# A change to a kernel

A Trainium2 kernel in raw Bass. Each change is traced through the code before it is run; then its result is given, and at the end why.

## The inputs

From the reference program:

~~~python
D_MODEL = 2048
BATCH = 1
SEQ = 256
DEPTH = 2
SSM_GROUP = 16
SSM_STATE = 64
SSM_GROUPS = D_MODEL // SSM_GROUP
HEAD_DIM = 128
N_HEADS = D_MODEL // HEAD_DIM
D_FF = 11 * D_MODEL // 4
CONV_WIDTH = 3
BLOCK_Q = 128
N_A_LAYERS = max(1, DEPTH // 2)
N_B_LAYERS = DEPTH - N_A_LAYERS
N_MOD = 6
NORM_EPS = 1e-6
STEP_MIN = 1e-3
STEP_MAX = 1e-1
FORGET_BIAS_MEAN = 3.0
kernel_name = "yoco_s5_fox_convffn_adaln"
~~~

The reference program's inputs, by name, type and shape:

~~~text
x: float32 [1, 256, 2048]
c: float32 [1, 2048]
mod_w: float32 [2, 2048, 12288]
mod_b: float32 [2, 12288]
norm_mix_g: float32 [2, 2048]
norm_ffn_g: float32 [2, 2048]
ssm_w_in: float32 [1, 2048, 2048]
ssm_log_step: float32 [1, 128]
ssm_a_re: float32 [1, 128, 64]
ssm_a_im: float32 [1, 128, 64]
ssm_b_re: float32 [1, 128, 64, 16]
ssm_b_im: float32 [1, 128, 64, 16]
ssm_c_re: float32 [1, 128, 16, 64]
ssm_c_im: float32 [1, 128, 16, 64]
ssm_d: float32 [1, 128, 16]
ssm_glu_w: float32 [1, 2048, 2048]
ssm_glu_b: float32 [1, 2048]
ssm_w_out: float32 [1, 2048, 2048]
kv_mod_w: float32 [2048, 4096]
kv_mod_b: float32 [4096]
kv_norm_g: float32 [2048]
kv_w: float32 [2048, 4112]
forget_b: float32 [16]
attn_w_q: float32 [1, 2048, 2048]
attn_w_out: float32 [1, 2048, 2048]
ffn_w_up: float32 [2, 2048, 11264]
ffn_conv_w: float32 [2, 3, 11264]
ffn_conv_b: float32 [2, 11264]
ffn_w_down: float32 [2, 5632, 2048]
final_norm_g: float32 [2048]
~~~

## The kernel

This version passes the check below. Parts that the changes do not touch are left out, as marked.

~~~python
from contextlib import ExitStack
import concourse.bass as bass
from concourse import mybir
F32 = mybir.dt.float32
F32R = mybir.dt.float32r
ALU = mybir.AluOpType
ACT = mybir.ActivationFunctionType
AX_X = mybir.AxisListType.X
P = 128
D = 2048
S = 256
KT = D // P
TB = S // P
FF = 11 * D // 4
FT = FF // P
HEADS = 16
GROUPS, STATE, GW = 128, 64, 16
# ... lines 18 to 21 left out
ROUND = 12582912.0
TWO_PI_1 = 6.28125
# ... lines 24 to 30 stand in the diff
GU = KT // UK
DU = FT // UK
SH_M0, SC_M0, G_M0, SH_F0, SC_F0, G_F0, SH_KV, SC_KV, SH_M1, SC_M1, G_M1, SH_F1, SC_F1, G_F1 = range(14)
U_IN = 0
U_GLU = U_IN + 2 * GU
U_OUT = U_GLU + 2 * GU
U_UP0 = U_OUT + 2 * GU
U_DOWN0 = U_UP0 + 11 * GU
U_K = U_DOWN0 + 2 * DU
U_V = U_K + 2 * GU
U_Q = U_V + 2 * GU
U_AO = U_Q + 2 * GU
U_UP1 = U_AO + 2 * GU
U_DOWN1 = U_UP1 + 11 * GU
U_END = U_DOWN1 + 2 * DU
XG = KT
XD0 = XG + 2 * GU + KT
XD1 = XD0 + 2 * DU + 3 * KT
# ... lines 49 to 59 stand in the diff
            emit(i * step, j)
def trunk(nc, x, c, mod_w, mod_b, norm_mix_g, norm_ffn_g, ssm_w_in, ssm_log_step, ssm_a_re, ssm_a_im,
# ... lines 62 to 65 left out
    with ctx:
        top = [16512]
        def sb(name, shape, dt=F32, at=None):
            n = 2 if dt == mybir.dt.bfloat16 else 4
            for d in shape[1:]:
                n *= d
            if at is None:
                at = top[0]
                top[0] += (n + 31) // 32 * 32
# ... lines 75 to 83 stand in the diff
        h = sb("h", [P, 2, KT, S], F32R)
        big_at = top[0]
        big = sb("big", [P, 3, KT, S])
        acc_at = top[0]
        mod_acc = sb("mod_acc", [P, D])
        ones = sb("ones", [P, P])
# ... lines 90 to 96 left out
        cT = sb("cT", [P, KT])
        half_pi = sb("half_pi", [P, 1])
        eps = sb("eps", [P, 1])
        scr_at = top[0]
# ... lines 101 to 103 left out
        def gain(n, kt=None):
            return gains[:, n * KT:(n + 1) * KT] if kt is None else gains[:, n * KT + kt:n * KT + kt + 1]
        u_t = big[:, 0]
# ... lines 107 to 109 left out
        ffg = sb("ffg", [P, 48, S], at=big_at)
# ... lines 111 to 122 left out
        prod = sb("prod", [P, 4, 2, S], at=scr_at)
        yb = sb("yb", [P, 2, S], at=scr_at + 8192)
# ... lines 125 to 130 stand in the diff
        fc = sb("fc", [P, 4, S], at=scr_at + 1536)
        fw_raw = sb("fw_raw", [P, KT, HEADS], at=scr_at + 5632)
# ... lines 133 to 135 left out
        att = sb("att", [P, 4, 384], at=scr_at + 5632)
        att_t = sb("att_t", [P, 2, 384], at=scr_at + 5632 + 6144)
# ... lines 138 to 144 stand in the diff
        x_loaded, nat_loaded, ab_loaded, bc_loaded, fw_loaded = (
            sem("x_loaded"), sem("nat_loaded"), sem("ab_loaded"), sem("bc_loaded"), sem("fw_loaded"))
        consts, silu_done, rest_loaded, b_loaded, c_loaded = (
            sem("consts"), sem("silu_done"), sem("rest_loaded"), sem("b_loaded"), sem("c_loaded"))
        prep_red, gs_done, fc_zero, iota_done, zhi_done, zlo_done, x_out, copied, f_act = (
            sem("prep_red"), sem("gs_done"), sem("fc_zero"), sem("iota_done"), sem("zhi_done"), sem("zlo_done"), sem("x_out"), sem("copied"), sem("f_act"))
        turned, turned_out = sem("turned"), sem("turned_out")
        prep_act, prep_dve, bar_done = sem("prep_act"), sem("prep_dve"), sem("bar_done")
# ... lines 153 to 159 stand in the diff
        s_sg, s_zg = sem("s_sg"), sem("s_zg")
        conv_act, conv_1, conv_2, silu_c, ffg_done = (
            sem("conv_act"), sem("conv_1"), sem("conv_2"), sem("silu_c"), sem("ffg_done"))
        fw_split, f_sum, f_evac, f_turn, f_step, f_cum, sel_done, mask_done = (
            sem(n) for n in ("fw_split", "f_sum", "f_evac", "f_turn", "f_step", "f_cum", "sel_done", "mask_done"))
        a_s, a_masked, a_max, a_neg, a_exp, a_rec, a_p, a_t, a_tc, a_o, a_ohi, a_olo = (
            sem(f"a_{n}") for n in ("s", "masked", "max", "neg", "exp", "rec", "p", "t", "tc", "o", "ohi", "olo"))
        o_scaled, o_turned, o_copied, stored = sem("o_scaled"), sem("o_turned"), sem("o_copied"), sem("stored")
        block = ctx.enter_context(nc.Block())
        def rows(w):
            return w.rearrange("(t p) n -> p t n", p=P)
        w_in_v, glu_v, w_out_v = rows(ssm_w_in[0]), rows(ssm_glu_w[0]), rows(ssm_w_out[0])
# ... lines 172 to 174 left out
        mod_v = [rows(mod_w[0]), rows(kv_mod_w), rows(mod_w[1])]
        def mod_section(s):
            return (0, s) if s < SH_KV else (1, s - SH_KV) if s < SH_M1 else (2, s - SH_M1)
# ... lines 178 to 191 stand in the diff
            def load_pair(wv, col, base, s=None):
                for g in range(2):
                    def one(k, j):
                        load_w(lambda r: wv[:, bass.ds(k * UK + (j * UK + r), 1), col + UC * g:col + UC * (g + 1)], base + GU * g + j, k)
                        if s is not None:
                            load_m(s, GU * g + j, k)
# ... lines 198 to 204 left out
            def load_down(layer, base, sections=None):
                for g in range(2):
                    def one(k, j, m):
                        load_w(lambda r: down_v[layer][:, bass.ds(k * UK + (j * UK + r), 1), UC * g:UC * (g + 1)], base + DU * g + j, k)
                        if m:
                            load_m(sections[g], j, k)
# ... lines 211 to 233 stand in the diff
                load_up(0, i + 1, U_UP0 + 16, i * 16, s=(SH_KV, i))
            with sp.Fori(0, 2) as i:
# ... lines 236 to 251 left out
        N_BATCH = 30
        @block.gpsimd
        def _(pool):
# ... lines 255 to 287 left out
            pool.wait_ge(turned_out, N_BATCH)
            s5(0)
            with pool.Fori(1, 8) as m:
# ... lines 291 to 296 stand in the diff
            pool.wait_ge(ffg_done, 11)
            pool.memset(fc[:, :, :], 0.0).then_inc(fc_zero, 1)
# ... lines 299 to 312 left out
        def _(act):
# ... lines 314 to 366 left out
                    turn_out(B_CT + 4 * n + b, c_t[:, n, 4 * b:4 * b + 4].rearrange("p t s -> p (t s)"), scale=(1.0, -1.0)[n])
            for n in range(2):
# ... lines 369 to 382 stand in the diff
                act.wait_ge(mod_ready, shift + 1)
                def one(k, j):
                    act.wait_ge(scaled, k + (KT * n + j + 1))
# ... lines 386 to 399 stand in the diff
                def f(g):
                    act.wait_ge(w_used, base + GU * (g + 1))
                    src = psum[:, 4 * g:4 * g + 4]
                    if len(dst(g).shape) == 4:
# ... lines 404 to 413 stand in the diff
                ge(act, s_prod, m * 8 + 2 * (q - 1))
                act.wait_ge(s_r, m * 4 + (q + 1))
# ... lines 416 to 420 left out
            def s5(m):
# ... lines 422 to 424 left out
                act.activation(u_t[:, bass.ds(m * 2, 2)], yb[:, :], ACT.Gelu_apprx_tanh).then_inc(s_g, 1)
            s5(0)
# ... lines 427 to 439 stand in the diff
                        t = 4 * b + j
                        act.activation(big[:, 1, 8 * g + t], psum[:, 4 * g + t // 2, S * (t % 2):S * (t % 2 + 1)], ACT.Sigmoid,
                                       bias=gain(GLUB, 8 * g + t)).then_inc(s_sg, 1)
                for b in range(2):
# ... lines 444 to 453 stand in the diff
                    act.wait_ge(w_used, g * GU + (up_base + GU))
                    for t in range(8):
                        tile = g * 4 + (t if t < 4 else t - 4 + FT)
                        a = act.activation(conv[:, t], psum[:, bank + t // 2, S * (t % 2):S * (t % 2 + 1)], ACT.Identity,
# ... lines 458 to 492 stand in the diff
            plain_pair(U_K, copy_out(U_K, 2, lambda g: big[:, 0, 8 * g:8 * g + 8].rearrange("p (b t) s -> p b (t s)", b=4)))
            plain_pair(U_V, copy_out(U_V, 4, lambda g: v_nat[:, :, UC * g:UC * g + UC].rearrange("p t (b n) -> p t b n", b=2)))
# ... lines 495 to 502 left out
            def heads(i):
# ... lines 504 to 509 left out
                for e in range(4):
                    act.wait_ge(a_t, i * 4 + (e + 1))
                    ge(act, a_o, i * 4 + (e - 1))
                    act.activation(att_t[:, e % 2], psum[:, 4 + e % 2, 0:384], ACT.Copy).then_inc(a_tc, 1)
# ... lines 514 to 516 left out
            def out_hi(i, e):
                act.wait_ge(a_o, i * 4 + (e + 1))
                act.activation(h[:, 0, bass.ds(i * 4 + e, 1)], psum[:, 6 + e % 2, 0:S].unsqueeze(1), ACT.Copy).then_inc(a_ohi, 1)
# ... lines 520 to 529 stand in the diff
        @block.vector
# ... lines 531 to 548 stand in the diff
                dve.tensor_tensor(modT[:, bass.ds(sdyn + s, 1)], psum[:, bank, 0:KT].unsqueeze(1),
# ... lines 550 to 567 stand in the diff
            mod_add(SH_M0, 1)
            RE, IM, DRE, DIM, MAG, TURN, SIN, COS, K1, K2, FR, FI = range(12)
            seen = [0]
            def pd(ins):
                ins.then_inc(prep_dve, 1)
# ... lines 573 to 623 left out
            for n, (a, b, op) in enumerate(((0, 1, ALU.subtract), (1, 0, ALU.add))):
                if n:
                    dve.wait_ge(bar_done, 4)
                dve.tensor_tensor(b_tmp[:, 0], b_raw[:, a], f_r, ALU.mult).then_inc(bar_done, 1)
                dve.tensor_tensor(b_tmp[:, 1], b_raw[:, b], f_i, ALU.mult).then_inc(bar_done, 1)
# ... lines 629 to 631 left out
                    dve.tensor_tensor(b_bar[r, n, :, g, :], b_tmp[r, 0], b_tmp[r, 1], op).then_inc(bar_done, 1)
                mod_add(SH_M0, 6 + n)
# ... lines 634 to 643 stand in the diff
                if sums is not None:
                    i, bank = sums
# ... lines 646 to 658 left out
                def scale_x(k, j):
                    dve.scalar_tensor_tensor(out=buf[:, bass.ds(k + j, 1)], in0=xT[:, bass.ds(k + j, 1)], scalar=gain_of(k + j),
                                             in1=rstd[:, :].unsqueeze(1), op0=ALU.mult, op1=ALU.mult).then_inc(scaled, 1)
                def rest(k, j):
                    dve.wait_ge(xhi_done, k + (XN[n] + j + 1))
                    dve.scalar_tensor_tensor(out=h[:, 1, bass.ds(k + j, 1)], in0=buf[:, bass.ds(k + j, 1)],
                                             scalar=modT[:, shift, bass.ds(k + j, 1)], in1=h[:, 0, bass.ds(k + j, 1)].bitcast(F32),
                                             op0=ALU.add, op1=ALU.subtract).then_inc(xlo_done, 1)
# ... lines 667 to 686 stand in the diff
                    dve.wait_ge(w_used, base + units * (g + 1))
                    dve.wait_ge(mod_ready, section + 1)
                    for t in range(8):
# ... lines 690 to 700 stand in the diff
                dve.wait_ge(s_v, m * 4 + (q + 1))
# ... lines 702 to 750 left out
            with dve.Fori(1, 8) as m:
                s5(m)
# ... lines 753 to 759 stand in the diff
                    dve.wait_ge(s_sg, t + 4)
                    dve.tensor_tensor(big[:, 1, t:t + 4], big[:, 1, t:t + 4], big[:, 0, t:t + 4], ALU.mult).then_inc(s_zg, 1)
                for b in range(2):
# ... lines 763 to 784 stand in the diff
                norm(n, sq, scale, shift, NF0 + layer, sums)
                def taps(g, bank):
                    for b in range(4):
                        dve.wait_ge(conv_act, g * 4 + (4 * gbase + b + 1))
                        for lag, tap, done in ((1, 1, conv_1), (2, 0, conv_2)):
                            if lag == 2:
                                dve.wait_ge(conv_1, g * 4 + (4 * gbase + b + 1))
                            for t in (2 * b, 2 * b + 1):
                                tile = g * 4 + (t if t < 4 else t - 4 + FT)
                                c0 = S * (t % 2)
                                ins = dve.scalar_tensor_tensor(
                                    out=conv[:, t, lag:], in0=psum[:, bank + b, c0:c0 + S - lag],
                                    scalar=convT[:, layer, tap, bass.ds(tile, 1)], in1=conv[:, t, lag:], op0=ALU.mult, op1=ALU.add)
# ... lines 798 to 836 stand in the diff
            pair(U_K, none, SC_F1)
            pair(U_V, none, G_F1)
            dve.wait_ge(f_sum, 1)
            dve.tensor_copy(f_nat[:, :, :], psum[:, 0, 0:TB * HEADS].rearrange("p (t n) -> p t n", t=TB)).then_inc(f_evac, 1)
            dve.wait_ge(f_turn, 1)
            dve.wait_ge(fc_zero, 1)
            dve.tensor_scalar(fc[0:HEADS, 0], psum[0:HEADS, 1, 0:S], fb[:, :], None, ALU.add).then_inc(f_step, 1)
# ... lines 844 to 855 left out
            def heads(i):
# ... lines 857 to 864 left out
                for e in range(4):
# ... lines 866 to 868 left out
                    for tb, (c0, c1) in enumerate(((0, P), (P, 3 * P))):
                        ins = dve.tensor_scalar(att[:, e, c0:c1], att[:, e, c0:c1], stat[:, 2, e, tb:tb + 1], None, ALU.mult)
                    ins.then_inc(a_p, 1)
                for e in range(4):
                    dve.wait_ge(a_ohi, i * 4 + (e + 1))
                    hd = bass.ds(i * 4 + e, 1)
                    dve.tensor_tensor(h[:, 1, hd], psum[:, 6 + e % 2, 0:S].unsqueeze(1), h[:, 0, hd].bitcast(F32),
                                      ALU.subtract).then_inc(a_olo, 1)
            dve.wait_ge(mask_done, 3)
            heads(0)
# ... lines 879 to 885 stand in the diff
            mm = lambda out, a, b, start=False: pe.matmul(out, a, b, start=start, stop=False, skip_group_check=True)
            def turn(b, blocks, ready=None):
                if ready is not None:
                    pe.wait_ge(*ready)
                ge(pe, turned_out, b - 7)
                c0 = 0
                for src in blocks:
                    n = src.shape[0]
                    ins = pe.transpose(psum[0:src.shape[1], b % 8, c0:c0 + n], src, ident[0:n, 0:n])
                    c0 += n
                ins.then_inc(turned, 1)
            def mod_sum(s, bank, sdyn=0):
                pe.wait_ge(mod_used, sdyn * KT + KT * (s + 1))
                for kt in range(KT):
                    ins = mm(psum[:, bank, kt:kt + 1], mod_acc[:, P * kt:P * (kt + 1)], ones[:, 0:1], kt == 0)
# ... lines 901 to 916 left out
                                            for i in range(4)], (bar_done, 4 * n + 4))
# ... lines 918 to 934 stand in the diff
                        c0 = k * UC + P * t
                        wh, wl = w_hi[:, sl, c0:c0 + P], w_lo[:, sl, c0:c0 + P]
                        acc = psum[:, bank + t // 2, S * (t % 2):S * (t % 2 + 1)]
                        mm(acc, wh, x_hi, first and k == 0 and t % 2 == 0)
# ... lines 939 to 964 stand in the diff
                b = 4 + 2 * (q % 2)
                ge(pe, s_rotm, m * 4 + (q - 1))
                n = m * 2 + q // 2
                for part in range(2):
                    for e in range(2):
                        r = slice(32 * (2 * (q % 2) + e), 32 * (2 * (q % 2) + e) + 32)
                        ins = mm(psum[:, b + e, S * part:S * (part + 1)], b_t[r, part, n], u_t[r, n], part == 0)
                ins.then_inc(s_bu, 1)
            def outputs(m, q):
# ... lines 974 to 976 left out
                for half in range(2):
                    pe.wait_ge(s_prod, m * 8 + (2 * q + half + 1))
                    for e in range(2):
                        r = slice(32 * (2 * (q % 2) + e), 32 * (2 * (q % 2) + e) + 32)
                        for i in range(2):
                            ins = mm(psum[r, q // 2, 0:S], c_t[:, half, n, r], prod[:, 2 * half + i, e],
                                     half == 0 and i == 0)
                    ins.then_inc(s_y, 1)
# ... lines 985 to 990 left out
            pe.wait_ge(copied, 2)
# ... lines 992 to 1009 stand in the diff
                        h_group(up_base + GU * g, 4 * g, dyn=p * 16)
                    if sections:
                        mod_sum(sections[0], 0, p)
# ... lines 1013 to 1030 stand in the diff
                        acc = [psum[:, bank + 2 * tb + e] for e in range(2)]
                        wh, wl = ([w[:, sl, k * UC + 512 * e:k * UC + 512 * (e + 1)] for e in range(2)] for w in (w_hi, w_lo))
# ... lines 1033 to 1036 left out
                        for e in range(2):
                            ins = mm(acc[e], x_lo, wh[e])
# ... lines 1039 to 1058 left out
            def heads(i):
# ... lines 1060 to 1071 left out
                def turn_p(e):
                    pe.wait_ge(a_p, i * 4 + (e + 1))
                    ge(pe, a_tc, i * 4 + (e - 1))
                    for b in range(3):
                        ins = pe.transpose(psum[:, 4 + e % 2, P * b:P * (b + 1)], att[:, e, P * b:P * (b + 1)], ident[:, :])
# ... lines 1077 to 1088 left out
            pe.wait_ge(copied, 8)
            pe.wait_ge(sel_done, 2)
# ... lines 1091 to 1099 stand in the diff
                for j in range(4):
                    ins = pe.transpose(psum[:, b % 4, P * j:P * (j + 1)], big[:, 0, 4 * (b % 4) + j, P * (b // 4):P * (b // 4 + 1)],
                                       ident[:, :])
                ins.then_inc(o_turned, 1)
# ... lines 1104 to 1122 left out
~~~

## The check

Each version is built for the chip and then run in the instruction-level simulator with its race detector on. The run must end, and the outputs must be finite and agree with the reference within bounds. A version can fail by a data race, a semaphore race, a deadlock, NaN or inf, wrong values, a read of memory that it has not written, or a refusal by the build. The simulator fills memory that was never written with NaN and refuses most reads of bytes that still belong to an earlier tile.

## Change 1, to the kernel above

~~~diff
--- before.py
+++ after.py
@@ -24,7 +24,7 @@
 TWO_PI_2 = 0.0019340515136718750
 TWO_PI_3 = 2 * PI - TWO_PI_1 - TWO_PI_2
 MASKED = -1.0e30
-NRAW, NSPLIT, NMOD = 4, 2, 2
+NW, NMOD, LEAD = 4, 2, 3
 UK = 2
 UC = 1024
 WF = UK * UC
@@ -49,11 +49,15 @@
 XN = (0, XG + 2 * GU, XD0 + 2 * DU, XD0 + 2 * DU + KT, XD0 + 2 * DU + 2 * KT)
 BANK_DOWN = (0, 4)
 PREP_DVE = 22
+FIRST = 2 * KT
 def flat(ap):
     return ap.rearrange("p a n -> p (a n)")
 def ge(eng, sem, value):
     if not (isinstance(value, int) and value <= 0):
         eng.wait_ge(sem, value)
+def ring(slots, i):
+    t = (12 if slots == 2 else 0) + 2 * (i % slots)
+    return slice(t, t + 2)
 def steps(eng, n, step, emit):
     with eng.Fori(0, n // step) as i:
         for j in range(step):
@@ -75,9 +79,11 @@
             return nc.alloc_sbuf_tensor_at(name, shape, dt, offset=at)
         def sem(name):
             return ctx.enter_context(nc.semaphore(name))
-        w_raw = sb("w_raw", [P, NRAW, WF])
-        w_hi = sb("w_hi", [P, NSPLIT, WF], F32R)
-        w_lo = sb("w_lo", [P, NSPLIT, WF], F32R)
+        raw_at = top[0]
+        w_raw = sb("w_raw", [P, NW, WF])
+        w_lo = sb("w_lo", [P, NW, WF], F32R, at=raw_at)
+        w_hi = sb("w_hi", [P, NW, WF], F32R)
+        first = sb("first", [P, NW, 2, D], at=raw_at)
         m_raw = sb("m_raw", [P, NMOD, D])
         xT = sb("xT", [P, KT, S])
         h_at = top[0]
@@ -125,6 +131,7 @@
         arg = sb("arg", [P, 2, 2, S], at=scr_at + 10240)
         prm = sb("prm", [P, 4, ST], at=scr_at + 14336)
         iota = sb("iota", [P, S], at=scr_at + 15360)
+        sqb = sb("sqb", [P, 8, S], at=scr_at + 8192)
         conv = sb("conv", [P, 8, S], at=scr_at)
         sel = sb("sel", [P, HEADS, P], at=acc_at)
         mask = sb("mask", [P, 384], at=scr_at)
@@ -138,7 +145,7 @@
         stat = sb("stat", [P, 3, 4, TB], at=scr_at + 5632 + 6144 + 3072)
         fb = sb("fb", [HEADS, 1], at=scr_at + 5632 + 6144 + 3072 + 96)
         psum = ctx.enter_context(nc.psum_tensor("psum_all", [P, 8, 512], F32))
-        w_full = [sem(f"w_full{i}") for i in range(NRAW)]
+        w_full = [sem(f"w_full{i}") for i in range(NW)]
         m_full = [sem(f"m_full{i}") for i in range(NMOD)]
         hi_done, lo_done, w_used = sem("hi_done"), sem("lo_done"), sem("w_used")
         mod_used, acc_ready, sum_ready, mod_ready = sem("mod_used"), sem("acc_ready"), sem("sum_ready"), sem("mod_ready")
@@ -153,7 +160,8 @@
         c_zero = sem("c_zero")
         sq_done, ss_done, r_done, scaled, xhi_done, xlo_done = (
             sem("sq_done"), sem("ss_done"), sem("r_done"), sem("scaled"), sem("xhi_done"), sem("xlo_done"))
-        evac = sem("evac")
+        ss_half = sem("ss_half")
+        first_full = [sem(f"first_full{i}") for i in range(NW)]
         s_v, s_k, s_r, s_abs, s_tab, s_bu = (sem(n) for n in ("s_v", "s_k", "s_r", "s_abs", "s_tab", "s_bu"))
         s_rotm, s_rota, s_z, s_prod, s_y, s_yd, s_g = (
             sem(n) for n in ("s_rotm", "s_rota", "s_z", "s_prod", "s_y", "s_yd", "s_g"))
@@ -178,14 +186,16 @@
         @block.sync
         def _(sp):
             def load_w(src, st, dyn=0):
-                if st >= NRAW:
-                    sp.wait_ge(lo_done, dyn + (st - NRAW + 1))
+                if st < NW:
+                    sp.wait_ge(mod_used, FIRST - 2 * (NW - 1 - st // 2))
+                else:
+                    sp.wait_ge(w_used, dyn + (st - NW + 1))
                 for k in range(UK):
-                    sp.dma_start(w_raw[:, st % NRAW, UC * k:UC * (k + 1)], src(k)).then_inc(w_full[st % NRAW], 16)
+                    sp.dma_start(w_raw[:, st % NW, UC * k:UC * (k + 1)], src(k)).then_inc(w_full[st % NW], 16)
             def load_m(s, kt, dyn=0, sdyn=0):
                 t, ms = mod_section(s)
                 st = KT * s + kt
-                if st >= NMOD:
+                if not (isinstance(sdyn, int) and isinstance(dyn, int)) or st >= FIRST + NMOD:
                     sp.wait_ge(mod_used, sdyn * KT + dyn + (st - NMOD + 1))
                 src = mod_v[t][:, bass.ds(dyn + kt, 1), bass.ds(sdyn * D + ms * D, D)]
                 sp.dma_start(m_raw[:, st % NMOD], src).then_inc(m_full[st % NMOD], 16)
@@ -211,23 +221,23 @@
                     steps(sp, KT, 4, lambda k, j: one(k, j, sections is not None))
                     for j in range(KT, DU):
                         one(0, j, False)
-            for kt in range(NMOD):
-                load_m(SH_M0, kt)
-            steps(sp, KT - NMOD, 2, lambda k, j: load_m(SH_M0, NMOD + j, k))
-            steps(sp, KT, 2, lambda k, j: load_m(SC_M0, j, k))
+            for n in range(FIRST // 2):
+                s, kt = n // (KT // 2), 2 * n % KT
+                ge(sp, mod_used, 2 * (n - NW + 1))
+                sp.dma_start(first[:, n % NW],
+                             mod_v[0][:, kt:kt + 2, D * s:D * (s + 1)]).then_inc(first_full[n % NW], 16)
             for j in range(2 * GU):
                 k, g = j % GU, j // GU
                 load_w(lambda r: w_in_v[:, UK * k + r, UC * g:UC * g + UC], U_IN + j)
-            for j in range(NRAW):
+            for j in range(NW):
                 load_w(lambda r: glu_v[:, UK * j + r, 0:UC], U_GLU + j)
-            steps(sp, KT, 2, lambda k, j: load_m(G_M0, j, k))
-            for j in range(NRAW, GU):
-                load_w(lambda r: glu_v[:, UK * j + r, 0:UC], U_GLU + j)
-            def glu_half(k, j):
-                load_w(lambda r: glu_v[:, bass.ds(k * UK + (j * UK + r), 1), UC:2 * UC], U_GLU + GU + j, k)
-                for e in range(2):
-                    load_m(SH_F0, 2 * j + e, k * 2)
-            steps(sp, GU, 4, glu_half)
+            for j in range(NMOD):
+                load_m(G_M0, j)
+            steps(sp, KT - NMOD, 2, lambda k, j: load_m(G_M0, NMOD + j, k))
+            for j in range(2 * GU):
+                if j >= NW:
+                    load_w(lambda r: glu_v[:, UK * (j % GU) + r, UC * (j // GU):UC * (j // GU + 1)], U_GLU + j)
+                load_m(SH_F0, j)
             load_pair(w_out_v, 0, U_OUT, SC_F0)
             load_up(0, 0, U_UP0, 0, s=(G_F0, 0))
             with sp.Fori(0, 2) as i:
@@ -291,6 +301,7 @@
                 s5(m)
             def gate(g, base):
                 pool.wait_ge(silu_c, g + (base + 1))
+                pool.wait_ge(conv_2, g * 4 + (4 * base + 4))
                 pool.tensor_tensor(ffg[:, bass.ds(g * 4, 4)], conv[:, 0:4], conv[:, 4:8], ALU.mult).then_inc(ffg_done, 1)
             with pool.Fori(0, 11) as g:
                 gate(g, 0)
@@ -369,14 +380,17 @@
                 for b in range(4):
                     turn_out(B_BT + 4 * n + b, b_t[:, n, 4 * b:4 * b + 4].rearrange("p t s -> p (t s)"))
             def hi(st, dyn=0):
-                act.wait_ge(w_full[st % NRAW], dyn * (16 * UK // NRAW) + 16 * UK * (st // NRAW + 1))
-                ge(act, w_used, dyn + (st - NSPLIT + 1))
-                act.activation(w_hi[:, st % NSPLIT], w_raw[:, st % NRAW], ACT.Copy).then_inc(hi_done, 1)
-            def squares(buf, ready):
-                act.wait_ge(*ready)
+                act.wait_ge(w_full[st % NW], dyn * (16 * UK // NW) + 16 * UK * (st // NW + 1))
+                if st < NW:
+                    act.wait_ge(mod_used, FIRST - 2 * (1 - st // 2))
+                act.activation(w_hi[:, st % NW], w_raw[:, st % NW], ACT.Copy).then_inc(hi_done, 1)
+            def squares(i, g):
+                if g:
+                    act.wait_ge(ss_half, i)
                 for b in range(4):
-                    act.activation(buf[:, 4 * b:4 * b + 4], xT[:, 4 * b:4 * b + 4], ACT.Square).then_inc(sq_done, 1)
-            def root(i, bank=7):
+                    act.wait_ge(x_out, KT * (i - 1) + 8 * g + 2 * b + 2)
+                    act.activation(sqb[:, 2 * b:2 * b + 2], xT[:, 8 * g + 2 * b:8 * g + 2 * b + 2], ACT.Square).then_inc(sq_done, 1)
+            def root(i, bank):
                 act.wait_ge(ss_done, i + 1)
                 act.activation(rstd[:, :], psum[:, bank, 0:S], ACT.Sqrt, scale=1.0 / D, bias=eps[:, :]).then_inc(r_done, 1)
             def norm_hi(buf, shift, n):
@@ -386,14 +400,14 @@
                     act.activation(h[:, 0, bass.ds(k + j, 1)], buf[:, bass.ds(k + j, 1)], ACT.Identity,
                                    bias=modT[:, shift, bass.ds(k + j, 1)]).then_inc(xhi_done, 1)
                 steps(act, KT, 4, one)
-            def ring_hi(src, unit0, i, k=0, t0=None):
-                ge(act, w_used, k + (unit0 + i - 1))
+            def ring_hi(src, unit0, i, slots, k=0, t0=None):
+                ge(act, w_used, k + (unit0 + i - slots + 1))
                 t = 2 * i if t0 is None else t0
-                act.activation(h[:, 0, 12 + 2 * (i % 2):14 + 2 * (i % 2)], src[:, bass.ds(k * 2 + t, 2)], ACT.Copy).then_inc(xhi_done, 1)
+                act.activation(h[:, 0, ring(slots, i)], src[:, bass.ds(k * 2 + t, 2)], ACT.Copy).then_inc(xhi_done, 1)
             def plain_pair(base, evac_out=None):
                 for g in range(2):
                     for j in range(GU):
-                        hi(base + GU * g + j + 2)
+                        hi(base + GU * g + j + LEAD)
                     if evac_out is not None:
                         evac_out(g)
             def copy_out(base, count, dst, scale=1.0):
@@ -404,10 +418,12 @@
                         src = src.rearrange("p (t b) n -> p t b n", t=TB)
                     act.activation(dst(g), src, ACT.Copy, scale=scale).then_inc(copied, 1)
                 return f
-            squares(big[:, 0], (turned_out, N_BATCH))
-            hi(U_IN)
-            hi(U_IN + 1)
-            root(0)
+            act.wait_ge(turned_out, N_BATCH)
+            for b in range(8):
+                act.activation(big[:, 0, 2 * b:2 * b + 2], xT[:, 2 * b:2 * b + 2], ACT.Square).then_inc(sq_done, 1)
+            for j in range(LEAD):
+                hi(U_IN + j)
+            root(0, 7)
             norm_hi(big[:, 0], SH_M0, 0)
             plain_pair(U_IN, copy_out(U_IN, 0, lambda g: u_t[:, 8 * g:8 * g + 8].rearrange("p (b t) s -> p b (t s)", b=4)))
             def tables(m, q):
@@ -427,13 +443,13 @@
             with act.Fori(1, 8) as m:
                 s5(m)
             for i in range(2):
-                ring_hi(u_t, U_GLU, i)
+                ring_hi(u_t, U_GLU, i, 2)
             for g in range(2):
                 for j in range(GU):
                     i = GU * g + j + 2
-                    hi(U_GLU + i)
+                    hi(U_GLU + i + LEAD - 2)
                     if i < 2 * GU:
-                        ring_hi(u_t, U_GLU, i, t0=2 * (i % GU))
+                        ring_hi(u_t, U_GLU, i, 2, t0=2 * (i % GU))
                 act.wait_ge(w_used, U_GLU + GU * (g + 1))
                 for b in range(2):
                     for j in range(4):
@@ -444,10 +460,9 @@
                     act.wait_ge(s_zg, 2 * g + b + 1)
                     t = 8 * g + 4 * b
                     act.activation(h[:, 0, t:t + 4], big[:, 1, t:t + 4], ACT.Copy).then_inc(zhi_done, 1)
-            plain_pair(U_OUT)
-            def ffn(layer, n, buf, sq, shift, up_base, down_base, gbase, ready):
-                squares(sq, ready)
-                root(1 if n == 1 else 3)
+            plain_pair(U_OUT, lambda g: squares(1, g))
+            def ffn(layer, n, sq, shift, up_base, down_base, gbase, n_sum):
+                root(n_sum - 1, 3)
                 norm_hi(sq, shift, n)
                 def taps(g, bank):
                     ge(act, ffg_done, g + gbase)
@@ -458,35 +473,35 @@
                                            scale=convT[:, layer, 2, bass.ds(tile, 1)], bias=convT[:, layer, 3, bass.ds(tile, 1)])
                         if t % 2:
                             a.then_inc(conv_act, 1)
-                    act.wait_ge(conv_2, g * 4 + (4 * gbase + 4))
+                    act.wait_ge(conv_2, g * 4 + (4 * gbase + 2))
                     act.activation(conv[:, 0:4], conv[:, 0:4], ACT.Silu).then_inc(silu_c, 1)
                 with act.Fori(0, 5) as p:
                     for g in range(2):
                         for j in range(GU):
-                            hi(up_base + GU * g + j + 2, p * 16)
+                            hi(up_base + GU * g + j + LEAD, p * 16)
                         taps(p * 2 + g, 4 * g)
-                for j in range(GU):
-                    hi(up_base + 10 * GU + j + 2)
+                for j in range(GU - LEAD):
+                    hi(up_base + 10 * GU + j + LEAD)
+                act.wait_ge(ffg_done, gbase + 2)
+                for i in range(LEAD):
+                    hi(down_base + i)
+                    ring_hi(ffg, down_base, i, 4)
                 taps(10, 0)
                 act.wait_ge(ffg_done, gbase + 11)
-                for i in range(2):
-                    ring_hi(ffg, down_base, i)
+                def down(i, k=0):
+                    if down_base + i < U_END:
+                        hi(down_base + i, k)
+                    if i < 2 * DU:
+                        ring_hi(ffg, down_base, i, 4, k, t0=2 * (i % DU))
                 for g in range(2):
-                    def one(k, j):
-                        i = DU * g + 2 + j
-                        hi(down_base + i, k)
-                        ring_hi(ffg, down_base, i, k, t0=4 + 2 * j)
-                    steps(act, DU - 2, 4, one)
-                    for i in (DU * (g + 1), DU * (g + 1) + 1):
-                        if down_base + i < U_END:
-                            hi(down_base + i)
-                        if g == 0:
-                            ring_hi(ffg, down_base, i, t0=2 * (i - DU))
-            ffn(0, 1, None, big[:, 2], SH_F0, U_UP0, U_DOWN0, 0, (x_out, 2))
-            squares(big[:, 0], (x_out, 4))
+                    steps(act, 16, 4, lambda k, j: down(DU * g + LEAD + j, k))
+                    for j in range(16 + LEAD, DU + LEAD):
+                        down(DU * g + j)
+                    squares(n_sum, g)
+            ffn(0, 1, big[:, 2], SH_F0, U_UP0, U_DOWN0, 0, 2)
+            root(2, 7)
             act.dma_start(fw_raw[:, :, :], kv_v[:, :, 2 * D:2 * D + HEADS]).then_inc(fw_loaded, 16)
             act.dma_start(fb[:, :], forget_b.rearrange("(h a) -> h a", a=1)).then_inc(fw_loaded, 16)
-            root(2)
             norm_hi(big[:, 0], SH_KV, 2)
             act.wait_ge(fw_loaded, 32)
             act.activation(fw_hi[:, :, :], fw_raw[:, :, :], ACT.Copy).then_inc(fw_split, 1)
@@ -520,10 +535,9 @@
             heads(0)
             with act.Fori(1, 4) as i:
                 heads(i)
-            plain_pair(U_AO)
-            ffn(1, 4, None, big[:, 2], SH_F1, U_UP1, U_DOWN1, 11, (x_out, 6))
-            squares(big[:, 0], (x_out, 8))
-            root(4)
+            plain_pair(U_AO, lambda g: squares(3, g))
+            ffn(1, 4, big[:, 2], SH_F1, U_UP1, U_DOWN1, 11, 4)
+            root(4, 7)
             for b in range(8):
                 act.wait_ge(o_turned, b + 1)
                 act.activation(out_nat[:, b // 4, 512 * (b % 4):512 * (b % 4 + 1)], psum[:, b % 4, :], ACT.Copy).then_inc(o_copied, 1)
@@ -531,18 +545,23 @@
         def _(dve):
             def lo(st, dyn=0):
                 dve.wait_ge(hi_done, dyn + (st + 1))
-                ge(dve, w_used, dyn + (st - NSPLIT + 1))
-                dve.tensor_tensor(w_lo[:, st % NSPLIT], w_raw[:, st % NRAW], w_hi[:, st % NSPLIT].bitcast(F32),
+                dve.tensor_tensor(w_lo[:, st % NW], w_raw[:, st % NW], w_hi[:, st % NW].bitcast(F32),
                                   ALU.subtract).then_inc(lo_done, 1)
             def mod_add(s, kt, dyn=0, sdyn=0):
                 st = KT * s + kt
-                dve.wait_ge(m_full[st % NMOD], sdyn * 128 + dyn * 8 + 16 * (st // NMOD + 1))
+                if s < 2:
+                    n = st // 2
+                    dve.wait_ge(first_full[n % NW], dyn * 2 + 16 * (n // NW + 1))
+                    block = first[:, n % NW, kt % 2]
+                else:
+                    dve.wait_ge(m_full[st % NMOD], sdyn * 128 + dyn * 8 + 16 * ((st - FIRST) // NMOD + 1))
+                    block = m_raw[:, st % NMOD]
                 if isinstance(dyn, int) and kt == 0:
                     ge(dve, sum_ready, sdyn + s)
-                    dve.tensor_scalar(mod_acc[:, :], m_raw[:, 0], cT[:, 0:1], None, ALU.mult).then_inc(mod_used, 1)
+                    dve.tensor_scalar(mod_acc[:, :], block, cT[:, 0:1], None, ALU.mult).then_inc(mod_used, 1)
                     return
                 dve.wait_ge(mod_used, sdyn * KT + dyn + st)
-                dve.scalar_tensor_tensor(out=mod_acc[:, :], in0=m_raw[:, st % NMOD], scalar=cT[:, bass.ds(dyn + kt, 1)],
+                dve.scalar_tensor_tensor(out=mod_acc[:, :], in0=block, scalar=cT[:, bass.ds(dyn + kt, 1)],
                                          in1=mod_acc[:, :], op0=ALU.mult, op1=ALU.add).then_inc(mod_used, 1)
             def mod_out(s, bank, sdyn=0):
                 dve.wait_ge(sum_ready, sdyn + (s + 1))
@@ -550,18 +569,18 @@
                                   mod_bias[:, bass.ds(sdyn * KT + s * KT, KT)].unsqueeze(1), ALU.add).then_inc(mod_ready, 1)
             def pair(base, evac, s=None, dyn=0, sdyn=0):
                 if s is not None:
-                    mod_add(s, 0, 0, sdyn)
-                    mod_add(s, 1, 0, sdyn)
-                for j in range(2, 2 * GU):
+                    for j in range(LEAD):
+                        mod_add(s, j, 0, sdyn)
+                for j in range(LEAD, 2 * GU):
                     lo(base + j, dyn)
-                    if j == GU + 1:
+                    if j == GU + LEAD - 1:
                         evac(0)
                     if s is not None:
                         mod_add(s, j, 0, sdyn)
-                lo(base + 2 * GU, dyn)
+                for j in range(LEAD):
+                    lo(base + 2 * GU + j, dyn)
                 if s is not None:
                     mod_out(s, 0, sdyn)
-                lo(base + 2 * GU + 1, dyn)
                 evac(1)
             dve.wait_ge(turned_out, B_C + 1)
             mod_add(SH_M0, 0)
@@ -634,10 +653,10 @@
             dve.wait_ge(consts, 5)
             dve.tensor_tensor_scan(out=iota[:, :], data0=iota[:, :], data1=iota[:, :], initial=0.0, op0=ALU.mult,
                                    op1=ALU.add).then_inc(iota_done, 1)
-            steps(dve, KT // 2, 2, lambda k, j: mod_add(SH_M0, KT // 2 + j, k))
-            mod_add(SC_M0, 0)
-            mod_add(SC_M0, 1)
-            steps(dve, KT - 2, 2, lambda k, j: mod_add(SC_M0, 2 + j, k))
+            for kt in range(KT // 2, KT):
+                mod_add(SH_M0, kt)
+            for kt in range(KT):
+                mod_add(SC_M0, kt)
             mod_out(SH_M0, 0)
             mod_out(SC_M0, 1)
             def norm(n, buf, scale, shift, g, sums=None, free=None):
@@ -667,20 +686,19 @@
                 if scale is None:
                     steps(dve, KT, 4, scale_x)
                     return
-                for j in range(4):
+                for j in range(2):
                     scale_x(0, j)
-                with dve.Fori(0, 3) as i:
-                    for j in range(4):
-                        scale_x(i * 4, j + 4)
-                    for j in range(4):
-                        rest(i * 4, j)
-                for j in range(4):
-                    rest(12, j)
-            def ring_lo(src, i, count, unit0, k=0, t0=None):
+                with dve.Fori(0, KT // 2 - 1) as i:
+                    for j in range(2):
+                        scale_x(i * 2, j + 2)
+                    for j in range(2):
+                        rest(i * 2, j)
+                for j in range(2):
+                    rest(KT - 2, j)
+            def ring_lo(src, i, count, slots, k=0, t0=None):
                 dve.wait_ge(xhi_done, k + (count + i + 1))
-                ge(dve, w_used, k + (unit0 + i - 1))
                 t = 2 * i if t0 is None else t0
-                r = slice(12 + 2 * (i % 2), 14 + 2 * (i % 2))
+                r = ring(slots, i)
                 dve.tensor_tensor(h[:, 1, r], src[:, bass.ds(k * 2 + t, 2)], h[:, 0, r].bitcast(F32), ALU.subtract).then_inc(xlo_done, 1)
             def add_to_x(base, units, section, banks=(0, 4)):
                 def f(g):
@@ -690,11 +708,11 @@
                         ins = dve.scalar_tensor_tensor(out=xT[:, 8 * g + t], in0=psum[:, banks[g] + t // 2, S * (t % 2):S * (t % 2 + 1)],
                                                        scalar=modT[:, section, 8 * g + t:8 * g + t + 1], in1=xT[:, 8 * g + t],
                                                        op0=ALU.mult, op1=ALU.add)
-                    ins.then_inc(x_out, 1)
+                        ins.then_inc(x_out, 1)
                 return f
             none = lambda g: None
-            lo(U_IN)
-            lo(U_IN + 1)
+            for j in range(LEAD):
+                lo(U_IN + j)
             norm(0, big[:, 0], SC_M0, SH_M0, NM0, (0, 7))
             pair(U_IN, none)
             def round_arg(m, q):
@@ -753,7 +771,7 @@
             for i in range(2):
                 if i == 0:
                     dve.wait_ge(s_g, 8)
-                ring_lo(u_t, i, XG, U_GLU)
+                ring_lo(u_t, i, XG, 2)
             def sigmoid_gate(g):
                 for b in range(2):
                     t = 8 * g + 4 * b
@@ -763,22 +781,18 @@
                     t = 8 * g + 4 * b
                     dve.wait_ge(zhi_done, 2 * g + b + 1)
                     dve.tensor_tensor(h[:, 1, t:t + 4], big[:, 1, t:t + 4], h[:, 0, t:t + 4].bitcast(F32), ALU.subtract).then_inc(zlo_done, 1)
-            for j in range(2, GU + 2):
+            mod_out(G_M0, 4)
+            for j in range(LEAD):
+                mod_add(SH_F0, j)
+            for j in range(LEAD, 2 * GU + LEAD):
                 lo(U_GLU + j)
-                ring_lo(u_t, j, XG, U_GLU, t0=2 * (j % GU))
-                if j == GU:
-                    mod_out(G_M0, 0 + 4)
-            sigmoid_gate(0)
-            for j in range(GU + 2, 2 * GU):
-                for e in range(2):
-                    mod_add(SH_F0, 2 * (j - GU - 2) + e)
-                lo(U_GLU + j)
-                ring_lo(u_t, j, XG, U_GLU, t0=2 * (j % GU))
-            for e in range(4):
-                mod_add(SH_F0, 2 * (GU - 2) + e)
-            lo(U_OUT)
+                if j - 1 < 2 * GU:
+                    ring_lo(u_t, j - 1, XG, 2, t0=2 * ((j - 1) % GU))
+                if j == GU + LEAD - 1:
+                    sigmoid_gate(0)
+                if j < 2 * GU:
+                    mod_add(SH_F0, j)
             mod_out(SH_F0, 0)
-            lo(U_OUT + 1)
             sigmoid_gate(1)
             pair(U_OUT, add_to_x(U_OUT, GU, G_M0), SC_F0)
             def ffn(layer, n, sq, scale, shift, gate_s, sums, up_base, down_base, gbase, count, sections):
@@ -798,39 +812,36 @@
                             ins.then_inc(done, 1)
                 with dve.Fori(0, 5) as p:
                     pair(up_base, lambda g: taps(p * 2 + g, 4 * g), G_F0 if sections else None, p * 16, p)
-                for j in range(2, GU + 2):
+                for j in range(LEAD, GU):
                     lo(up_base + 10 * GU + j)
+                for i in range(LEAD):
+                    lo(down_base + i)
+                    ring_lo(ffg, i, count, 4)
                 taps(10, 0)
-                dve.wait_ge(ffg_done, gbase + 11)
-                for i in range(2):
-                    ring_lo(ffg, i, count, down_base)
                 out = add_to_x(down_base, DU, gate_s, (4, 0))
                 for g in range(2):
                     s = sections[g] if sections else None
-                    def one(k, j, with_m):
-                        i = DU * g + 2 + j
-                        lo(down_base + i, k)
-                        ring_lo(ffg, i, count, down_base, k, t0=4 + 2 * j)
-                        if with_m:
-                            mod_add(s, 2 + j, k)
+                    def down(i, k=0, block=None):
+                        if down_base + i < U_END:
+                            lo(down_base + i, k)
+                        if i < 2 * DU:
+                            ring_lo(ffg, i, count, 4, k, t0=2 * (i % DU))
+                        if block is not None:
+                            mod_add(s, block, k)
+                    if s is None:
+                        steps(dve, 16, 4, lambda k, j: down(DU * g + LEAD + j, k))
+                    else:
+                        for j in range(LEAD):
+                            mod_add(s, j)
+                        steps(dve, 12, 4, lambda k, j: down(DU * g + LEAD + j, k, LEAD + j))
+                        for j in range(12 + LEAD, 16 + LEAD):
+                            down(DU * g + j, 0, j if j < KT else None)
+                    for j in range(16 + LEAD, DU + LEAD):
+                        down(DU * g + j)
                     if s is not None:
-                        mod_add(s, 0)
-                        mod_add(s, 1)
-                        steps(dve, 12, 4, lambda k, j: one(k, j, True))
-                        for j in range(12, DU - 2):
-                            one(0, j, j < KT - 2)
-                    else:
-                        steps(dve, DU - 2, 4, lambda k, j: one(k, j, False))
-                    for e in range(2):
-                        i = DU * (g + 1) + e
-                        if e and s is not None:
-                            mod_out(s, BANK_DOWN[g])
-                        if down_base + i < U_END:
-                            lo(down_base + i)
-                        if g == 0:
-                            ring_lo(ffg, i, count, down_base, t0=2 * (i - DU))
+                        mod_out(s, BANK_DOWN[g])
                     out(g)
-            ffn(0, 1, big[:, 2], SC_F0, SH_F0, G_F0, (1, 7), U_UP0, U_DOWN0, 0, XD0, (G_M1, SH_F1))
+            ffn(0, 1, big[:, 2], SC_F0, SH_F0, G_F0, (1, 3), U_UP0, U_DOWN0, 0, XD0, (G_M1, SH_F1))
             norm(2, big[:, 0], SC_KV, SH_KV, NKV, (2, 7))
             dve.wait_ge(fw_split, 1)
             dve.tensor_tensor(fw_lo[:, :, :], fw_raw[:, :, :], fw_hi[:, :, :].bitcast(F32), ALU.subtract).then_inc(fw_split, 1)
@@ -879,7 +890,7 @@
             with dve.Fori(1, 4) as i:
                 heads(i)
             pair(U_AO, add_to_x(U_AO, GU, G_M1))
-            ffn(1, 4, big[:, 2], SC_F1, SH_F1, G_F1, (3, 7), U_UP1, U_DOWN1, 11, XD1, None)
+            ffn(1, 4, big[:, 2], SC_F1, SH_F1, G_F1, (3, 3), U_UP1, U_DOWN1, 11, XD1, None)
             norm(5, big[:, 0], None, None, NFIN, (4, 7))
         @block.tensor
         def _(pe):
@@ -918,17 +929,17 @@
             pe.wait_ge(turned_out, N_BATCH)
             mod_sum(SH_M0, 0)
             mod_sum(SC_M0, 1)
-            def sums(i, buf, bank):
-                for kt in range(KT):
-                    if kt % 4 == 0:
-                        pe.wait_ge(sq_done, 4 * i + kt // 4 + 1)
-                    ins = mm(psum[:, bank, 0:S], ones[:, :], buf[:, kt], kt == 0)
-                ins.then_inc(ss_done, 1)
+            def sums(i, g, buf, bank):
+                for kt in range(8):
+                    if kt % 2 == 0:
+                        pe.wait_ge(sq_done, 8 * i + 4 * g + kt // 2 + 1)
+                    ins = mm(psum[:, bank, 0:S], ones[:, :], buf[:, kt], g == 0 and kt == 0)
+                ins.then_inc(ss_done if g else ss_half, 1)
             def unit(st, dyn, bank, xt, x_ready, first=False):
                 pe.wait_ge(lo_done, dyn + (st + 1))
                 for sem_, value in x_ready:
                     pe.wait_ge(sem_, value)
-                sl = st % NSPLIT
+                sl = st % NW
                 for k in range(UK):
                     x_hi, x_lo = xt(k)
                     for t in range(8):
@@ -939,26 +950,32 @@
                         mm(acc, wh, x_lo)
                         ins = mm(acc, wl, x_hi)
                 ins.then_inc(w_used, 1)
-            def group(base, n, bank, xt, ready, dyn=0):
+            def group(base, n, bank, xt, ready, dyn=0, n_sum=None):
                 def one(k, j, first=False):
                     unit(base + j, dyn + k, bank, lambda r: xt(k, j, r), ready(k, j), first)
-                one(0, 0, True)
-                one(0, 1)
-                with pe.Fori(0, n // 2 - 1) as i:
-                    for j in range(2):
-                        one(i * 2, 2 + j)
-            def h_group(base, bank, dyn=0, made=None):
+                for j in range(NW):
+                    one(0, j, j == 0)
+                if n_sum is not None:
+                    sums(*n_sum)
+                if n >= 3 * NW:
+                    with pe.Fori(0, n // NW - 1) as i:
+                        for j in range(NW):
+                            one(i * NW, NW + j)
+                for j in range(n // NW * NW if n >= 3 * NW else NW, n):
+                    one(0, j)
+            def h_group(base, bank, dyn=0, made=None, n_sum=None):
                 group(base, GU, bank, lambda k, j, r: [flat(h[:, n, bass.ds(k * UK + (j * UK + r), 1)]) for n in range(2)],
-                      lambda k, j: [(made[0], k * UK + (made[1] + UK * (j + 1)))] if made else [], dyn)
-            def h_pair(base, made=None):
+                      lambda k, j: [(made[0], k * UK + (made[1] + UK * (j + 1)))] if made else [], dyn, n_sum)
+            def h_pair(base, made=None, n_sum=None):
                 h_group(base, 0, made=made)
-                h_group(base + GU, 4)
-            def ring_group(stage, first_unit, n, bank, count):
+                h_group(base + GU, 4, n_sum=n_sum)
+            def ring_group(stage, first_unit, n, bank, count, slots, n_sum=None):
                 def tiles(k, j, r):
-                    t = 12 + 2 * ((first_unit + j) % 2) + r
+                    t = ring(slots, first_unit + j).start + r
                     return h[:, 0, t], h[:, 1, t]
-                group(stage + first_unit, n, bank, tiles, lambda k, j: [(xlo_done, k + (count + first_unit + j + 1))])
-            sums(0, big[:, 0], 7)
+                group(stage + first_unit, n, bank, tiles, lambda k, j: [(xlo_done, k + (count + first_unit + j + 1))], n_sum=n_sum)
+            for g in range(2):
+                sums(0, g, big[:, 0, 8 * g:8 * g + 8], 7)
             pe.wait_ge(mod_ready, 2)
             h_pair(U_IN, (xlo_done, XN[0]))
             def inputs(m, q):
@@ -992,18 +1009,18 @@
             for m in range(8):
                 s5(m)
             pe.wait_ge(s_yd, 16)
-            ring_group(U_GLU, 0, GU, 0, XG)
             mod_sum(G_M0, 4)
+            ring_group(U_GLU, 0, GU, 0, XG, 2)
             pe.wait_ge(mod_ready, G_M0 + 1)
-            ring_group(U_GLU, GU, GU, 4, XG)
+            ring_group(U_GLU, GU, GU, 4, XG, 2)
             mod_sum(SH_F0, 0)
             pe.wait_ge(mod_ready, SH_F0 + 1)
             pe.wait_ge(zlo_done, 4)
-            h_pair(U_OUT)
+            h_pair(U_OUT, n_sum=(1, 0, sqb, 3))
             mod_sum(SC_F0, 0)
             pe.wait_ge(mod_ready, SC_F0 + 1)
-            def ffn(i, sq, up_base, down_base, x0, count, sections):
-                sums(i, sq, 7)
+            sums(1, 1, sqb, 3)
+            def ffn(n_sum, up_base, down_base, x0, count, sections):
                 pe.wait_ge(xlo_done, x0 + KT)
                 with pe.Fori(0, 5) as p:
                     for g in range(2):
@@ -1013,18 +1030,18 @@
                         pe.wait_ge(mod_ready, p + (sections[0] + 1))
                 h_group(up_base + 10 * GU, 0)
                 for g in range(2):
-                    ring_group(down_base, DU * g, DU, 4 * (1 - g), count)
+                    ring_group(down_base, DU * g, DU, 4 * (1 - g), count, 4, (n_sum, 0, sqb, 7) if g else None)
                     if sections:
                         mod_sum(sections[1 + g], BANK_DOWN[g])
                         pe.wait_ge(mod_ready, sections[1 + g] + 1)
-            ffn(1, big[:, 2], U_UP0, U_DOWN0, XN[1], XD0, (G_F0, G_M1, SH_F1))
-            sums(2, big[:, 0], 7)
+                sums(n_sum, 1, sqb, 7)
+            ffn(2, U_UP0, U_DOWN0, XN[1], XD0, (G_F0, G_M1, SH_F1))
             h_pair(U_K, (xlo_done, XN[2]))
             mod_sum(SC_F1, 0)
             pe.wait_ge(mod_ready, SC_F1 + 1)
             def v_unit(st, bank, kt, first=False):
                 pe.wait_ge(lo_done, st + 1)
-                sl = st % NSPLIT
+                sl = st % NW
                 for k in range(UK):
                     for tb in range(TB):
                         x_hi, x_lo = (h[:, n, kt + k, P * tb:P * (tb + 1)] for n in range(2))
@@ -1091,9 +1108,9 @@
             pe.wait_ge(f_cum, 1)
             for i in range(4):
                 heads(i)
-            h_pair(U_AO, (a_olo, 0))
-            ffn(3, big[:, 2], U_UP1, U_DOWN1, XN[4], XD1, None)
-            sums(4, big[:, 0], 7)
+            h_pair(U_AO, (a_olo, 0), (3, 0, sqb, 3))
+            sums(3, 1, sqb, 3)
+            ffn(4, U_UP1, U_DOWN1, XN[4], XD1, None)
             pe.wait_ge(scaled, 6 * KT)
             for b in range(8):
                 ge(pe, o_copied, b - 3)
~~~

### Trace

1. Hunks in order.
 - `NW, NMOD, LEAD = 4, 2, 3`, `FIRST = 32`, `ring(slots, i)`.
 - `w_lo` is laid over `w_raw`, `w_hi` gets 4 slots, and `first` lies at `raw_at`. `sqb` is at `scr_at + 8192`. New semaphores are `ss_half` and `first_full`.
 - SP: `load_w` and `load_m` waits, paired first loads, reordered GLU, G_M0 and SH_F0.
 - Pool: `gate` also waits `conv_2`.
 - ACT: `hi`, `squares`, `root`, `ring_hi`, `taps`, and the down loops.
 - DVE: `lo`, `mod_add`, `pair`, `norm` pipeline, `ring_lo`, `x_out` per tile, GLU loop, down.
 - PE: `sums` in halves, `group` by 4, sums placed inside groups, banks 3 and 7.

2. Space. `w_raw` is 4·8192 = 32768 bytes and `w_hi` is 32768, so the old 8 slots are still 8. `first` is 4·16384 = 65536 and covers both exactly. `sqb` spans scr_at+8192 to +16384, where `iota` also ends.

3. Are the bytes of `first` free before weights land? Slot n waits `2 * (n - NW + 1)`; n=4 needs mod_used 2, so blocks 0 and 1 are read. `w_raw` 0,1 lie over slot 0, whose last load is n=12 (blocks 24, 25); the wait is 32-6 = 26. `w_raw` 2,3 wait 28. `w_hi` 0,1 lie over slot 2 (n=14, blocks 28, 29) and `hi` waits 30; `w_hi` 2,3 wait 32. All four counts are exact.

4. In-place `lo`: can a reload or a new `hi` come early? `load_w` waits `w_used >= st-3`, meaning unit st-4 has been multiplied. `hi(st)` waits for that load's full 32, and `lo` waits `hi_done`. The removed w_used waits in `hi` and `lo` are therefore carried by `w_full`. Both DMAs on one `w_full` belong to one unit and the full sum is awaited. Dynamic offsets are multiples of 4 (16p, or steps of 4), so `st % NW` holds. `v_unit` takes no dynamic offset in its `lo_done` wait or slot.

5. `m_raw`: st=32,33 need no wait, and st=34 waits mod_used 33. `m_full` counts from `(st - FIRST)//2+1`; dyn*8 and sdyn*128 match 16 per two blocks. Consistent.

6. LEAD and the load order: `load_pair` issues w then m. `load_m` 2 of a section needs block 0 added; DVE adds block 0 only after the previous `pair` has done lo +16 to +18, needing w 0, 1, 2. Weight 2 is issued before block 2, so no cycle. The body of `load_up` is left out; its order is not seen. `load_down` is w then m as well.

7. GLU: SP loads units 16..19, G_M0, then w/m alternately. DVE adds SH_F0 0..2, then at j=3 lo(19), ring_lo(2), add 3; j=10 runs `sigmoid_gate(0)`; j=18 does lo(34). ACT at j=0 does hi(19) and ring_hi(2), which waits w_used 17; PE unit 16 needs only ring 0. The last trip is hi(34). The sequences match. PE's `mod_sum(G_M0, 4)` follows `s_yd` 16, and bank 4 is rewritten only after `mod_ready` G_M0+1. The s5 body is largely left out.

8. `sums(1, 0, sqb, 3)` starts bank 3 after sq_done 9, which proves only x_out 2, while DVE still has to read tiles 6 and 7 from bank 3. Does PE write too soon? PE reaches the sums after unit U_OUT+11, which waits lo_done for lo(+11). In `pair`, `evac(0)` runs at j = 10, before lo(+11). The Trainium skill calls VectorE's queue strict FIFO, with the next op starting only after the pipe empties, so those reads are over. That gate closes it. In down, bank 7 is read by `out(0)`, after down 24; the fourth unit of group 1 is 25, whose lo follows. The same argument covers AO.

9. `act.wait_ge(ss_half, i)`: `sums(0,0)` already makes it 1, so squares(1,1) is met before `sums(1,0)`; it looks one short. Is `sqb` overwritten while PE reads it? squares(1,1) also waits x_out 10, which follows `evac(1)` waiting w_used for all 16 units. Unit 15 comes after `sums(1,0)` in PE order, and the skill says matmuls complete in program order. The later increment covers the reads. For i=2 the wait is unit 43, after sums at unit 25. The short wait is harmless.

10. Do the interleaved sums deadlock? ACT does hi(+3..+10), then squares(1,0), needing DVE's `evac(0)`, which needs units 0..7 only. hi(+11) follows, PE unit 11, then sums. In down, ACT does hi and ring_hi through 24, squares, then 25; DVE matches with 3..24 then `out(0)`. `sq_done` is 8 per norm, and x_out 16 per residual, matching `KT * (i - 1)`.

11. Early ring: `ring_hi` for down 0..2 writes h tiles 0..5 while up group 10 still reads h. It waits w_used down_base+i-3, i.e. up10 units 0..i+4 finished; tiles 2i, 2i+1 belong to unit i. ffg tiles 0..5 are covered by ffg_done gbase+2. `ring_lo` inherits the wait through `xhi_done`. PE unit 0 of down writes banks 4..7 after lo(down 0), after taps(9,4).

12. Down loops: ACT runs 3..18 then 19..24; DVE runs 3..14, 15..18, 19..24. For g=1, t0 = 2*(i % 22), i=25 giving tile 6. PE runs units 0..3, a loop 4..19, then 20, 21; slot (22+j)%4 equals ACT's. The guards are `i < 2 * DU` and `U_END`.

13. Taps: silu of conv tiles 0..3 needs conv_2 of b=0,1, hence +2; Pool's added wait +4 covers tiles 4..7. `norm`: scale 0,1; trip 0 scales 2,3 and rests 0,1; the tail rests 14,15. ACT trails `scaled`, so nothing cycles.

14. `sqb` overlaps: `fb` at +14944 is loaded after `root(2, 7)`, so ss_done 3 proves PE's reads. att and att_t end before squares(3). Old scratch ends before squares(1). `root(1,3)` and `root(3,3)` read bank 3, and norm takes (1,3) and (3,3). In these two norms h is rewritten only after ss_done, past every reading unit.

15. Forecast: no fault follows from the printed lines. The riskiest access is the bank-3 start in step 8, closed by lo(+11) following `evac(0)`. The main remaining uncertainty is the load order in the unseen `load_up`. The version is expected to pass.

Verdict before the run: it passes the check (chance of passing: 80 in 100).

### Result

The version passed the check.

## Why change 1 passed

A near version read memory that it had not written, or went out of bounds:

~~~text
RuntimeError: Attempt to read data for sbuf tensor sqb_91 (id: 48) accessed memory that's potentially conflicting with
  - fb_103 (line 79, 
~~~

From that version to this one:

~~~diff
--- before.py
+++ after.py
@@ -500,7 +500,7 @@
                     squares(n_sum, g)
             ffn(0, 1, big[:, 2], SH_F0, U_UP0, U_DOWN0, 0, 2)
+            root(2, 7)
             act.dma_start(fw_raw[:, :, :], kv_v[:, :, 2 * D:2 * D + HEADS]).then_inc(fw_loaded, 16)
             act.dma_start(fb[:, :], forget_b.rearrange("(h a) -> h a", a=1)).then_inc(fw_loaded, 16)
-            root(2, 7)
             norm_hi(big[:, 0], SH_KV, 2)
             act.wait_ge(fw_loaded, 32)
~~~

`sqb` runs from `scr_at + 8192` to 16384 and `fb` starts at `scr_at + 5632 + 6144 + 3072 + 96` = 14944, so `fb` lies in `sqb` tile 6. PE reads that tile in `sums(n_sum, 1, sqb, 7)` of the first `ffn`. The `fb` load on ACT's queue has no wait of its own. Here `root(2, 7)` stands before it: `act.wait_ge(ss_done, i + 1)` asks for 3, which only the last matmul of that sum gives, and matmuls complete in program order. `fw_raw`, 5632 to 6656, misses `sqb`.

The near version issues both loads before `root(2, 7)`. ACT has issued its squares there, but nothing shows that PE has read them. The message reports a read of `sqb_91` conflicting with `fb_103`; the message as printed stops before naming an instruction, but in the code only the matmuls of `sums` read `sqb`. The rule, from the message and the aliasing offsets in the code, is that a new tensor's write by another instruction must be ordered behind the last read of the old one's bytes that it overwrites.

The bank 3 start is also closed by semaphores: ACT's `hi` of unit +11 follows `squares(1, 0)`, whose last wait is `x_out` 8.

On a chip. No chip run of this version is shown, and a pass in the simulator leaves that open.

The trace in hindsight. The forecast was right. Step 14 decided it: `fb` at +14944 "is loaded after `root(2, 7)`", with ss_done 3 covering PE's reads; the near run fails when that order is undone. Step 15 nevertheless ranks bank 3 as the riskiest access.

Step 8 is false where it says "the next op starting only after the pipe empties": the Trainium skill's VectorE page adds that a next op that is not held starts earlier. The conclusion stands by x_out 8 before `hi` of +11 of `U_OUT` (40 for `U_AO`), and by x_out 24 before `hi` of down 25 in the first `ffn` (56 in the second).

The counts of the other steps agree with the code, the short `ss_half` wait of step 9 included. Step 6 rested on the left-out `load_up`; the pass settles that load order for the simulator.

To carry over. When a scratch tensor is laid over a later one, compute both byte ranges and check that the later load, also a DMA on another engine's queue, is issued behind a wait on the last reader, not merely the last writer.
